# A change to a kernel

A Trainium2 kernel in raw Bass. Each change is traced through the code before it is run; then its result is given, and at the end why.

## The inputs

From the reference program:

~~~python
D_MODEL = 1024
BATCH = 1
SEQ = 512
DEPTH = 2
GRID_W = 64
CTX_LEN = 256
HEAD_DIM = 64
N_HEADS_A = 8
N_KV_A = 2
N_HEADS_B = 8
N_KV_B = 2
BRANCH_WIDTH = 512
CONV_K = 3
WINDOW = 128
Q_BLOCK = 128
N_BRANCH = 3
N_EXPERTS = 16
EXPERT_HIDDEN = 1024
CAPACITY_FACTOR = 2
ROPE_BASE = 10000.0
EPS = 1e-6
NEG_INF = -1e30
KV_A = N_KV_A * HEAD_DIM
KV_B = N_KV_B * HEAD_DIM
KV_END = 2 * KV_A + 2 * KV_B
OFF_QA = KV_END
OFF_QB = OFF_QA + N_HEADS_A * HEAD_DIM
OFF_CONV = OFF_QB + N_HEADS_B * HEAD_DIM
OFF_GATE = OFF_CONV + 3 * BRANCH_WIDTH
PROJ_WIDTH = OFF_GATE + N_BRANCH * D_MODEL
DEPTH_2 = 1
A_HEAD_DIM = 64
A_HEADS_PER_GROUP = 4
A_GROUPS = ((128, 1), (512, 4), (2048, 16))
A_HEADS = A_HEADS_PER_GROUP * len(A_GROUPS)
A_WIDTH = A_HEADS * A_HEAD_DIM
A_OUT = A_HEADS_PER_GROUP * A_HEAD_DIM
A_ROT_DIM = A_HEAD_DIM // 4
A_ROPE_THETA = 500000.0
B_HEADS = 8
B_NOPE = 64
B_ROPE = 32
B_QK = B_NOPE + B_ROPE
B_V = 64
B_Q_RANK = 512
B_KV_RANK = 256
B_ROPE_THETA = 10000.0
def setup_inputs(seed=0):
    out = dict(first_inputs(seed))
    for name, value in second_inputs(seed + 1).items():
        if name != "x":
            out[name + "_2"] = value
    return out
def setup_inputs(seed=0):
    import zlib
    import numpy as np
    out = dict(_drawn_inputs(seed))
    spreads = {}
    factors = {'g_mix': 3.532,
     'g_ffn': 4.627,
     'qg_a': 8.0,
     'kg_a': 8.0,
     'qg_b': 8.0,
     'kg_b': 8.0,
     'sink_b': 8.0,
     'b_gate_2': 64.0,
     'mla_q_norm_2': 22.68,
     'norm_mix_pre_2': 6.072,
     'mla_kv_norm_2': 8.0,
     'w_o_a_2': 3.127,
     'norm_mix_post_2': 8.0,
     'norm_mlp_pre_2': 8.0,
     'norm_mlp_post_2': 21.702}
    for name, (base, spread) in spreads.items():
        noise = np.random.default_rng([zlib.crc32(name.encode()), seed]).standard_normal(out[name].shape)
        drawn = base * np.exp(spread * noise) if base else spread * noise
        out[name] = __import__('jax').numpy.asarray(drawn.astype(out[name].dtype))
    for name, factor in factors.items():
        out[name] = (out[name] * factor).astype(out[name].dtype)
    return out
~~~

## The kernel

This version passes the check below. Parts that the changes do not touch are left out, as marked.

~~~python
from contextlib import ExitStack
import numpy as np
import concourse.bass as bass
from concourse import mybir
F32 = mybir.dt.float32
BF16 = mybir.dt.bfloat16
F32R = mybir.dt.float32r
U32 = mybir.dt.uint32
ALU = mybir.AluOpType
ACT = mybir.ActivationFunctionType
AX = mybir.AxisListType.X
D = 1024
# ... lines 13 to 15 left out
KD = 8
# ... lines 17 to 58 left out
    at, off = {}, 0
    for n, a in parts.items():
        at[n] = (off, a.shape[1])
# ... lines 62 to 71 left out
    def up(self, stage, *name):
        self.n += 1
        assert self.settled or (stage, name) not in self.value
        self.value[stage, name] = self.n
        return self.sem, 1
    def at(self, stage, *name):
        return self.sem, self.value[stage, name] if self.settled else 1
class Banks:
    def __init__(self, tiles):
        self.tiles, self.of, self.held = tiles, {}, {}
# ... lines 82 to 84 left out
    def take(self, key, *freed):
        tile, when = self.queue.pop(0)
        self.queue.append((tile, freed))
        self.of[key] = tile
        return tile, when
    def in_order(self):
        at = {id(tile): n for n, tile in enumerate(self.tiles)}
        self.queue.sort(key=lambda x: at[id(x[0])])
    def hold(self, key, *freed):
        tile, when = self.queue.pop(0)
        self.held[key] = (tile, freed)
        self.of[key] = tile
# ... lines 97 to 100 left out
    def then_inc(self, sem, by):
        return self
    def wait_ge(self, sem, value):
        return self
    def matmul(self, *a, **k):
        return self
# ... lines 107 to 112 left out
    def wait_ge(self, sem, value):
        if self.counts.get(id(sem), 0) < value:
            self.counts[id(sem)] = value
            self.e.wait_ge(sem, value)
# ... lines 117 to 132 left out
        self.tensor_copy, self.tensor_reduce, self.reciprocal = e.tensor_copy, e.tensor_reduce, e.reciprocal
        self.max, self.match_replace, self.memset, self.stream_shuffle = e.max, e.match_replace, e.memset, e.stream_shuffle
        self.max_index, self.transpose = e.max_index, e.transpose
class Weights:
    def __init__(self, key, slots):
        self.key, self.slots = key, slots
        self.pieces, self.units, self.n, self.unit, self.plain, self.heads = [], [], 0, {}, {}, set()
    def split(self, name, cols, *pieces):
        first, size = self.n, 0
        for srcs, many in pieces:
# ... lines 143 to 145 left out
        self.unit[name] = len(self.units)
# ... lines 147 to 152 left out
class Slots:
    def __init__(self, aps, sems, once=0, first=None):
        self.aps, self.sems, self.count, self.n, self.turn = aps, sems, [0] * len(sems), 0, len(aps) - once
        self.first = first or range(len(aps))
# ... lines 157 to 175 left out
def build(nc, I, cst, cmask, crope, at, out):
    ctx = ExitStack()
    with ctx:
        def sb(name, cols, dt=F32):
            return ctx.enter_context(nc.sbuf_tensor(name, [128, cols], dt))
        def sem(name):
            return ctx.enter_context(nc.semaphore(name))
        arena_at = -(-nc.sbuf_base // 32) * 32
        arena = sb("arena", 4 * 6144)
        AR = lambda a, n: arena[:, a:a + n]
        XT = AR(0, 6144).rearrange("p (k t) -> p k t", k=KD)
        R1, R2 = 12288, 18432
        tmp_at = -(-nc.sbuf_base // 32) * 32
        tmp = sb("tmp", 5632)
        C = sb("consts", cst.shape[1])
        K = lambda n: C[:, at[n][0]:at[n][0] + at[n][1]]
        MB = sb("maskb", NMASK, BF16)
        ones = sb("ones", 128)
        PT = sb("PT", 256)
        mod = sb("mod", 2 * 96)
# ... lines 196 to 198 left out
        eps = sb("eps", 1)
        wr = sb("wr", 256)
        sm = sb("sm", 64)
        aff = sb("aff", 192)
        ring = sb("ring", KEPT * SLOT)
        rows = tmp[:, 4864:5120]
        whole = ctx.enter_context(nc.psum_tensor("ps", [128, 4096], F32))
        bank = Banks([whole[:, 1024 * i:1024 * i + 1024] for i in range(4)])
# ... lines 207 to 209 left out
        s_c, s_m, s_x, s_r, s_out, s_rows, s_sk, s_cr = (
            sem(n) for n in ("s_c", "s_m", "s_x", "s_r", "s_out", "s_rows", "s_sk", "s_cr"))
# ... lines 212 to 225 left out
        p_pt, p_xt, p_mod, p_modt, dn, p_bo, p_n, a_hd, a_sc, a_tr, a_pv, p_br, p_rt, p_xs, e_in, e_tr, e_dn, e_cb, p_out = signals(
            "p_pt", "p_xt", "p_mod", "p_modt", "dn", "p_bo", "p_n", "a_hd", "a_sc", "a_tr", "a_pv", "p_br", "p_rt", "p_xs",
            "e_in", "e_tr", "e_dn", "e_cb", "p_out")
        c_st, c_mod, hi, c_xh, c_ev, c_sq, c_ln, c_ex, n_sq, n_ln, n_rs, a_ex, a_pt, a_rb, g_sg, r_act, c_xs, e_si, e_y, c_out = signals(
            "c_st", "c_mod", "hi", "c_xh", "c_ev", "c_sq", "c_ln", "c_ex", "n_sq", "n_ln", "n_rs", "a_ex", "a_pt", "a_rb", "g_sg",
            "r_act", "c_xs", "e_si", "e_y", "c_out")
        d_st, d_mod, d_md, lo, d_y, d_xl, d_sw, d_z, d_s, d_o, d_cv, a_rm, a_ng, a_su, a_rc, a_tl, a_ov, d_wg, d_xo, r_dve, e_hb, e_ht, e_st, d_lz, d_ff, d_an, d_out = signals(
            "d_st", "d_mod", "d_md", "lo", "d_y", "d_xl", "d_sw", "d_z", "d_s", "d_o", "d_cv", "a_rm", "a_ng", "a_su", "a_rc", "a_tl", "a_ov",
            "d_wg", "d_xo", "r_dve", "e_hb", "e_ht", "e_st", "d_lz", "d_ff", "d_an", "d_out")
        l_rc, l_na, l_ma, l_an = signals("l_rc", "l_na", "l_ma", "l_an")
# ... lines 236 to 245 left out
        def select_memory(l):
# ... lines 247 to 251 left out
            m.rows = m.stack.enter_context(nc.sbuf_tensor(f"rows{l}", [128, 1024 * n], F32))[:, :].rearrange("p (c d) -> p c d", c=n)
            return m
        def expert_memory(l):
            m = Mem()
            m.stack = ctx.enter_context(ExitStack())
            if l:
                m.hbuf = AR(10240, 2048)
                m.stack.enter_context(nc.sbuf_tensor("early1", [128, EARLY[1] * SLOT], F32))
# ... lines 260 to 264 left out
            m.stack.enter_context(nc.sbuf_tensor("apart", [128, 512], F32))
# ... lines 266 to 273 left out
        with nc.sbuf_tensor("ada", [128, 12288], F32) as ada:
# ... lines 275 to 291 left out
        QUERIES, MERGED1, RING1, EARLY1, CONVOLVED, HALF_MERGED, VALUES, STRIPS = (0, 1), 2, (3, 4, 5), range(6, 12), (12, 13), 14, 15, 16
        identb = MB[:, MI:MI + 128]
        ident = K("ident")
# ... lines 295 to 297 left out
        modv = mod[:, :].rearrange("p (l j w) -> p l j w", l=2, w=2)
        A1v = A1[:, :].rearrange("p (l m k w) -> p l m k w", l=2, m=2, w=2)
        MR0 = TR = tmp[:, 3840:4352]
        ACC = [tmp[:, 4352 + 512 * i:4864 + 512 * i] for i in (0, 1)]
        RS = tmp[:, 5376:5632].rearrange("p (s q w b) -> p s q w b", s=2, q=4, w=2)
# ... lines 303 to 305 left out
        sqr = [tmp[:, i * 768:(i + 1) * 768] for i in range(2)]
        rst = tmp[:, 1536:2304]
        raw2 = [tmp[:, 2304 + i * 768:3072 + i * 768] for i in range(2)]
        work = [tmp[:, i * 768:(i + 1) * 768] for i in range(5)]
        stat = [sm[:, 8 * i:8 * i + 8] for i in range(8)]
        xload = AR(R1, 6144).rearrange("p (c d) -> p c d", c=6)
        QO = AR(6144, 6144).rearrange("p (c t) -> p c t", c=8)
        MG = AR(R1, 6144).rearrange("p (c t) -> p c t", c=8)
        OC = AR(R2, 3072).rearrange("p (c t) -> p c t", c=4)
        KT = AR(R2 + 3072, 1536).rearrange("p (c t) -> p c t", c=2)
        VT = AR(R2 + 4608, 1536).rearrange("p (c d) -> p c d", c=6)
        XS0 = AR(R1, 3072).rearrange("p (b k c) -> p b k c", b=4, k=8)
        XS1 = AR(R1, 4096).rearrange("p (b k c) -> p b k c", b=4, k=8)
# ... lines 319 to 322 left out
        qol, ocl, brh = (nc.alloc_sbuf_tensor_at(n, [128, c], F32R, offset=arena_at + 4 * o)[:, :].rearrange("p (c t) -> p c t", t=T0)
                         for n, o, c in (("qol", 6144, 6144), ("ocl", R2, 3072), ("brh", R2 + 3072, 3072)))
        GX = gx[:, :].rearrange("p (g t) -> p g t", g=8)
        YX = [[[y[:, 1024 * j:1024 * j + 1024] for j in (0, 1)] for y in ys] for ys in ((y0, y1), (y2, y3))]
        LISTS = [[AR(R2 + 768 * i, 768) for i in range(4)], [AR(10240 + 512 * i, 512) for i in range(4)]]
        affT = aff[:, 0:96].rearrange("p (t e) -> p t e", t=6)
        TAKE, PICK = aff[:, 96:112].bitcast(U32), aff[:, 112:144]
# ... lines 330 to 335 stand in the diff
               **{(0, k): ADA_L[:, 1024 * (k - 3):1024 * (k - 3) + 1024] for k in range(3, 8)},
               **{(1, k): AR(6144 + 1024 * k, 1024) for k in range(6)},
               **{(1, k): ADA_H[:, 3072 + 1024 * (k - 6):3072 + 1024 * (k - 6) + 1024] for k in (6, 7)}}
        ORDER = {0: [(0, k) for k in range(5)], 1: [(0, k) for k in range(5, 8)] + [(1, k) for k in range(6)], 2: [(1, 6), (1, 7)]}
        PARTS = ((0,), (1,))
        def ada_columns(h, k):
# ... lines 342 to 350 left out
        def spread(groups, slots):
            tasks = iter([(g, c) for g in groups for c in range(5)])
            return {slot: [x for _, x in zip(range(many), tasks)] for slot, many in slots}
# ... lines 354 to 454 left out
        for i, of in enumerate(ES[1].sems):
# ... lines 456 to 463 left out
        def halves_of(X, u):
            first, last, cols, size = X.units[u]
# ... lines 466 to 468 left out
        def split_pieces(X, u):
            first, last = X.units[u][:2]
# ... lines 471 to 480 left out
        def act_high(e, X, u, only=None):
# ... lines 482 to 484 left out
            for q, (s, srcs, many, kind, what, arrived) in split_pieces(X, u)[slice(None) if only is None else slice(only, only + 1)]:
# ... lines 486 to 489 left out
                e.activation(in_heads(X, u, m.WH[:, o:o + many]), heads_of(X, u, halves.aps[s], many), ACT.Copy).then_inc(*hi.up(X.key, q))
        def dve_low(e, X, u, only=None):
# ... lines 492 to 499 left out
        def sp_dense(e, X, before, between={}):
# ... lines 501 to 509 left out
        def pe_linear3(e, X, name, M, T, key, *freed, low=None):
# ... lines 511 to 523 left out
            i.then_inc(*dn.up(X.key, u))
        def pe_values3(e, X, name, chunks, low, key, *freed, behind=None):
# ... lines 526 to 534 left out
            first = X.units[u][0]
            for k in range(KD):
                if k % 4 == 0:
                    e.wait_ge(*lo.at(X.key, first + k // 4))
# ... lines 539 to 544 left out
                if k == 3:
                    i.then_inc(*dn.up(X.key, u, "half"))
                if behind and k < KD - 1:
                    behind(k)
            i.then_inc(*dn.up(X.key, u))
        def aside(t, c):
            return t[:, 2 * c:2 * c + 2, 512:768]
        def act_aside(e, X, what, src, c):
            m = MD[int(X.key[1])]
            e.activation(aside(m.XH, c), src[:, c, 0:NX].rearrange("p (h t) -> p h t", h=2), ACT.Copy).then_inc(*c_xh.up(X.key, what, c))
# ... lines 555 to 559 left out
        def pe_aside(e, X, name, what, M, kn, o, last, key, *freed):
# ... lines 561 to 572 left out
            if last:
                i.then_inc(*dn.up(X.key, u))
            else:
                i.then_inc(*p_br.up(X.key, "aside", name, o))
        def pe_mod(e, part, ks):
# ... lines 578 to 589 left out
            if ks[-1] == KD - 1:
                i.then_inc(*p_mod.up("mod", part))
        def act_mod(e, part):
            e.wait_ge(*p_mod.at("mod", part))
            for h in PARTS[part]:
                e.activation(MR0[:, 256 * h:256 * h + 256], bank.of["mod"][:, 512 * h:512 * h + 256], ACT.Copy).then_inc(*c_mod.up("mod", h))
        def pe_modt(e, part):
            ps = bank.of["mod"]
            for h in PARTS[part]:
                e.wait_ge(*c_mod.at("mod", h))
# ... lines 600 to 602 left out
                i.then_inc(*p_modt.up("mod", 0, h))
            if part == len(PARTS) - 1:
                bank.back("mod")
        def dve_mod(e, part):
            for h in PARTS[part]:
                e.wait_ge(*p_modt.at("mod", 0, h))
# ... lines 609 to 618 left out
        def dve_gain(e, pair, many=2):
# ... lines 620 to 635 left out
                        e.tensor_scalar(ACC[w], src, csv[:, 0, w:w + 1], None, ALU.mult).then_inc(*d_md.up("mod", g, k, w))
# ... lines 637 to 651 left out
        def pe_fold(e, pair):
# ... lines 653 to 658 left out
            sums = RS[:, pair % 2, :, 0:many].rearrange("p q w (k g) -> p g q w k", g=4)
# ... lines 660 to 670 left out
            e.tensor_tensor(o, ps, b.unsqueeze(3).broadcast_to([128, 4, 4, many]), ALU.add).then_inc(*d_mod.up("mod", pair, 1))
            if n2 != 1:
                dve_gain(e, pair, many)
        def act_square(e, stage, k, src, T, bufs, total=None, seen=lambda t: t):
# ... lines 675 to 696 left out
        def act_square_tail(e, stage, k, many, src, T, bufs, total, seen=lambda t: t):
# ... lines 698 to 724 left out
        def pe_total(e, stage, kn, T, total, last):
            pe_norm_take(e, stage)
            ps = bank.of["norm", stage]
            e.wait_ge(*l_na.at(stage, kn - 2))
            for a, b in segs(T):
                e.matmul(ps[:, a:b], ones[:, :], total[:, a:b], start=True, stop=False)
            e.wait_ge(*n_sq.at(stage, kn - 1))
            for a, b in segs(T):
                i = e.matmul(ps[:, a:b], ones[:, :], last[:, a:b], start=False, stop=True)
            i.then_inc(*p_n.up(stage, kn - 1))
        def act_rstd(e, stage, kn, T, n):
            r = rst[:, 0:T]
            e.wait_ge(*p_n.at(stage, kn - 1))
            e.activation(r, bank.of["norm", stage][:, 0:T], ACT.Ln, bias=eps[:, 0:1], scale=1.0 / n).then_inc(*n_ln.up(stage))
            e.wait_ge(*n_ln.at(stage))
            e.activation(r, r, ACT.Exp, scale=-0.5).then_inc(*n_rs.up(stage))
# ... lines 741 to 797 left out
            e.tensor_copy(PT[:, 0:128], bank.of["bias"][:, 0:128]).then_inc(*d_st.up("st", "bias"))
# ... lines 799 to 814 left out
                e.tensor_copy(PT[:, 128:256], bank.of["rows"][:, 0:128]).then_inc(*d_st.up("st", "PT"))
        def dve_masks(e):
            e.wait_ge(s_sink, 16)
            e.tensor_scalar(less[:, :], sink[:, :], -1.0, None, ALU.mult).then_inc(*d_st.up("st", "less"))
            e.wait_ge(s_m, 16)
            e.tensor_copy(MB[:, :], AR(R2, NMASK)).then_inc(*d_st.up("st", "mask"))
# ... lines 821 to 865 left out
        def act_split_mod(e, l, k):
            m, X = MD[l], WX[l]
            for w, (a, b) in enumerate(segs(T0)):
                e.wait_ge(*d_y.at(X.key, k, w))
                e.activation(m.XH[:, k, a:b], raw2[k % 2][:, a:b], ACT.Identity,
                             bias=mcol(l, 0, k, w)).then_inc(*c_xh.up(X.key, "mod", k, w))
# ... lines 872 to 919 left out
        def dve_rope(e, stage, n, T, M, sin, dst, lo_, normed, swap=SWAP16):
# ... lines 921 to 1069 left out
        def dve_soft(e, A, i):
# ... lines 1071 to 1077 left out
            if s["sink"] is None:
                e.tensor_scalar(ng, mx, -s["scale"], None, ALU.mult).then_inc(*a_ng.up(A.stage, i))
            else:
                f = lambda t: t if s["U"] == 2 else t.rearrange("p (g b) -> p g b", g=2)
                less, sk = s["sink"]
                e.scalar_tensor_tensor(out=f(ng), in0=f(mx), scalar=-s["scale"], in1=less, op0=ALU.mult, op1=ALU.min).then_inc(*a_ng.up(A.stage, i))
                e.wait_ge(*a_ng.at(A.stage, i))
                e.tensor_tensor(f(A.small(i, 3)), f(ng), sk, ALU.add).then_inc(*a_ng.up(A.stage, i, "sink"))
        def act_soft(e, A, i):
# ... lines 1087 to 1094 left out
            if s["sink"] is not None:
                e.wait_ge(*a_ng.at(A.stage, i, "sink"))
                e.activation(A.small(i, 3), A.small(i, 3), ACT.Exp).then_inc(*a_ex.up(A.stage, i, "sink"))
        def dve_sums(e, A, i):
# ... lines 1099 to 1103 left out
            e.reciprocal(A.small(i, 0), A.small(i, 2)).then_inc(*a_rc.up(A.stage, i))
# ... lines 1105 to 1117 left out
        def act_turn(e, A, i):
# ... lines 1119 to 1123 left out
            e.activation(dst, src, ACT.Copy).then_inc(*a_pt.up(A.stage, i))
# ... lines 1125 to 1134 left out
        def pe_product(e, A, g):
            pv = A.groups[g]["pv"]
            first = A.ends[g - 1] + 1 if g else 0
# ... lines 1138 to 1153 left out
        def act_product(e, A, g):
# ... lines 1155 to 1157 left out
            e.activation(whole_product, turned.of[A.stage, "o", g], ACT.Copy).then_inc(*a_rb.up(A.stage, g))
# ... lines 1159 to 1293 left out
        def act_branch0(e, br, c):
            e.activation(brh[:, c, :], branch_source(br)[:, c, :], ACT.Copy).then_inc(*c_xh.up("x0", br, c))
# ... lines 1296 to 1299 left out
        def pe_branch0(e, br, d, dd, freed):
# ... lines 1301 to 1313 left out
            if dd:
                i.then_inc(*dn.up("x0", u))
            else:
                i.then_inc(*p_br.up("x0", "aside", ("b", br, d), 0))
        def branched(l, br, d):
            if d % 2:
                return dn.at(f"x{l}", WX[l].unit["b", br, d])
            return p_br.at(f"x{l}", "aside", ("b", br, d + 1), 0)
        def pe_merge(e, l):
# ... lines 1323 to 1334 left out
                                continue
                            pe_aside(e, X, ("b", br, d), br, 128, 4, 128 * dd, dd, (X.key, "b", br, d - 1 + dd),
                                     d_wg.at(X.key, t - 1 + dd))
            for d in range(KD):
                pe_linear3(e, X, ("o", d), 128, T, (X.key, "o", d), d_xo.at(X.key, d), low=(lambda k: d_xl.at(X.key, "out", k)) if d == 0 else None)
                if ("o", d) in FOLDS[l]:
# ... lines 1341 to 1347 stand in the diff
            if 0 in blocks:
                ps, when = bank.hold((f"e{l}", "lgp"), r_dve.at(f"e{l}", "lgp"))
                for w in when:
                    e.wait_ge(*w)
                e.wait_ge(*r_dve.at(f"e{l}", "wr"))
            ps = bank.of[f"e{l}", "lgp"]
            e.wait_ge(*d_xo.at(WX[l].key, blocks[-1]))
            for k in blocks:
                for w, (a, b) in enumerate(segs(T)):
                    o = 128 * w + 16 * k
                    i = e.matmul(ps[32 * (k % 4):32 * (k % 4) + 32, a:b], RW[:, o:o + 32], XT[:, k, a:b],
                                 start=k < 4, stop=k > 3, skip_group_check=True)
            if 7 in blocks:
                i.then_inc(*p_rt.up(f"e{l}", "lgp"))
                bank.back((f"e{l}", "lgp"))
        def act_merge(e, l):
            X = WX[l]
            T = T0 if l == 0 else NX
            for br in range(3):
                if br:
                    e.wait_ge(*dn.at(X.key, X.unit["b", br - 1, 7]))
# ... lines 1369 to 1373 left out
                for d in range(KD):
                    t = 8 * br + d
                    act_high(e, X, X.unit["g", br, d] + 1)
                    e.wait_ge(*dn.at(X.key, X.unit["g", br, d]))
# ... lines 1378 to 1382 left out
            e.wait_ge(*dn.at(X.key, X.unit["g", 2, 7]))
            for d in range(KD):
                e.wait_ge(*(l_ma.at(X.key, 16 + d)))
                e.activation(MD[l].XH[:, d, 0:T], MG[:, d, 0:T], ACT.Copy).then_inc(*c_xh.up(X.key, "out", d))
            for d in range(KD):
                act_high(e, X, X.unit["o", d] + 1)
                if d:
                    e.wait_ge(*d_xo.at(X.key, d - 1))
# ... lines 1391 to 1397 stand in the diff
            def weigh(br, d):
                t = 8 * br + d
                g = work[t % 5][:, 0:T]
                e.wait_ge(*g_sg.at(X.key, t))
                e.wait_ge(*branched(l, br, d))
# ... lines 1403 to 1431 left out
            e.wait_ge(s_r, 32)
            e.wait_ge(*dn.at(X.key, X.unit["b", 2, 7]))
            e.memset(RW[:, 128 * many:128 * many + 16], 0.0).then_inc(*r_dve.up(f"e{l}", "wr0"))
            e.wait_ge(*d_mod.at("mod", 3 * l + 2, "A"))
            for w in range(many):
                e.tensor_tensor(RW[:, 128 * w:128 * w + 128].rearrange("p (k e) -> p k e", e=16), wrv[:, l],
                                A1v[:, l, 1, :, w:w + 1].broadcast_to([128, 8, 16]), ALU.mult).then_inc(
                                    *r_dve.up(f"e{l}", *(("wr",) if w == many - 1 else ("wr", w))))
            for d in range(KD):
                dve_low(e, X, X.unit["o", d] + 1)
                e.wait_ge(*dn.at(X.key, X.unit["o", d]))
                for w, (a, b) in enumerate(segs(T)):
                    e.scalar_tensor_tensor(out=XT[:, d, a:b], in0=bank.of[X.key, "o", d][:, a:b], scalar=mcol(l, 2, d, w), in1=XT[:, d, a:b],
                                           op0=ALU.mult, op1=ALU.add).then_inc(*d_xo.up(X.key, *((d,) if b == T else (d, "x"))))
                for task in TASKS[l].get(("o", d), []):
# ... lines 1447 to 1452 stand in the diff
            for br in (1, 2):
                for d in range(KD):
                    t = 8 * br + d
                    e.wait_ge(*d_wg.at(X.key, t))
                    if br == 2:
                        e.wait_ge(*l_ma.at(X.key, t - 8))
                    e.tensor_tensor(MG[:, d, 0:T], MG[:, d, 0:T], work[t % 5][:, 0:T], ALU.add).then_inc(*l_ma.up(X.key, t))
            for k in range(1, KD - 1):
                pool_square(e, f"f{l}", k, T, sqr, tmp[:, 2304:3072])
        def choice(l):
            ntc = 6 - 2 * l
            sides = [(0, 512, 64, 0, 4)] + ([] if l else [(512, 768, 32, 4, 6)])
            return f"e{l}", T0 if l == 0 else NX, ntc, sides
        def pe_choice(e, l):
            st, T, ntc, sides = choice(l)
            L_, (BEST, FOUND, INDEX) = LISTS[l], FOUNDS[l]
            m = ME[l]
            def rows(c):
                ps, when = bank.take((st, "h2", c), r_act.at(st, "h2", c))
                for w in when:
                    e.wait_ge(*w)
# ... lines 1474 to 1504 stand in the diff
            e.wait_ge(*r_dve.at(st, "mu"))
            for a, b, cap, c0, c1 in sides:
                r = 8 * c0
                for j in range((c1 - c0) // 2):
# ... lines 1509 to 1516 stand in the diff
            e.wait_ge(*r_dve.at(st, "index"))
            if l == 0:
                e.matmul(ps[0:64, 0:16], INDEX[0:16, :], ident[0:16, 0:16], start=True, stop=True, skip_group_check=True)
            for n, of in enumerate((INDEX, BEST)):
                for j in (0, 1):
                    i = e.matmul(ps[64 * j:64 * j + 64, 16 + 8 * n:24 + 8 * n], of[0:16, :], ident[0:16, j:16:2],
                                 start=n == 0 and (l == 1 or j == 1), stop=True, skip_group_check=True)
            if l == 0:
                e.matmul(ps[64:96, 512:528], INDEX[32:48, 0:32], ident[32:48, 32:48], start=True, stop=True, skip_group_check=True)
                for n, of in enumerate((INDEX, BEST)):
                    for h in (0, 1):
                        for x in (0, 1):
                            r = 64 * h + 32 * x
                            i = e.matmul(ps[r:r + 32, 528 + 8 * n:536 + 8 * n], of[32:48, 0:32], ident[32:48, 32 + x:48:2],
                                         start=n == 0 and r != 64, stop=True, skip_group_check=True)
            i.then_inc(*p_rt.up(st, "ix"))
# ... lines 1533 to 1540 left out
        def pe_rows(e, l, n, half=0):
# ... lines 1542 to 1553 left out
            for j in range(4 if l else 8):
                if l:
                    i = e.transpose(tile[:, 128 * j:128 * j + 128], block_of(1, MO[1].taken[:, n % 4], 4 * half + j), ident)
                else:
                    i = e.transpose(tile[:, 128 * j:128 * j + 96], block_of(0, MO[0].taken[0:96, n % 2], j), ident[0:96, 0:96])
            i.then_inc(*p_xs.up(st, n, half))
        def act_rows(e, l, n, half=0):
# ... lines 1561 to 1567 left out
            for k in range(4 * half, 4 * half + 4) if l else range(KD):
                if l:
                    e.activation(XS1[:, n % 4, k], tile[:, 128 * (k % 4):128 * (k % 4) + 128], ACT.Identity, bias=RS1[:, 8 + k:9 + k],
                                 scale=RS1[:, k:k + 1]).then_inc(*c_xs.up(st, n, k))
                    continue
                for w, (a, b) in enumerate(((0, 64), (64, 96))):
                    e.activation(XS0[:, n % 4, k, a:b], tile[:, 128 * k + a:128 * k + b], ACT.Identity, bias=mcol(0, 3, k, w),
                                 scale=A1v[:, 0, 1, k, w:w + 1]).then_inc(*c_xs.up(st, n, *((k,) if w else (k, "x"))))
        def act_choice(e, l):
            st, T, ntc, sides = choice(l)
            m = ME[l]
# ... lines 1579 to 1590 stand in the diff
                e.wait_ge(*r_act.at(st, "h2", c))
                e.dma_start(h2d[l][128 * c:128 * c + 128, :], ME[l].rows[:, c]).then_inc(s_hs, 16)
        def dve_choice(e, l):
            st, T, ntc, sides = choice(l)
# ... lines 1595 to 1616 stand in the diff
                e.tensor_tensor(af[:, 4:6], lg[:, 4:6], wide_st[:, 4:6], ALU.subtract).then_inc(*r_dve.up(st, "af"))
                e.memset(L_[3][32:64, 0:192], 0.0).then_inc(*r_dve.up(st, "lists"))
            e.wait_ge(*r_dve.at(st, "af"))
            e.wait_ge(*r_act.at(st, "ex"))
            e.tensor_reduce(s1, af, AX, ALU.add).then_inc(*r_dve.up(st, "su"))
            e.wait_ge(*r_dve.at(st, "su"))
            e.reciprocal(s1, s1).then_inc(*r_dve.up(st, "over"))
            e.wait_ge(*r_dve.at(st, "over"))
            e.tensor_tensor(af, af, wide_st, ALU.mult).then_inc(*r_dve.up(st, "mu"))
            E, W0, W1, _ = L_
# ... lines 1627 to 1629 left out
            e.wait_ge(*p_rt.at(st, "E"))
            for a, b, cap, c0, c1 in sides:
                r = 8 * c0
                e.tensor_copy(E[r:r + 32, 0:(b - a) // 2], bank.of[st, "E"][r:r + 32, 0:(b - a) // 2]).then_inc(
                    *r_dve.up(st, *(("E",) if c1 == ntc else ("E", "x"))))
# ... lines 1635 to 1652 left out
            e.stream_shuffle(other[0:p, :], L_[3][0:p, 0:128], [(i + 16) % 32 for i in range(32)]).then_inc(*r_dve.up(st, "other"))
            e.wait_ge(*r_dve.at(st, "other"))
            for a, b, cap, c0, c1 in reversed(sides):
                name = () if c0 == 0 else ("c",)
                rows = slice(8 * c0, 8 * c0 + 16)
# ... lines 1658 to 1668 left out
            e.wait_ge(*p_rt.at(st, "ix"))
            ps = bank.of[st, "ix"]
            if l == 0:
                e.tensor_copy(TAKE[0:64, :], ps[0:64, 0:16]).then_inc(*r_dve.up(st, "take", "x"))
                e.tensor_scalar(TAKE[64:96, :], ps[64:96, 512:528], float(NX), None, ALU.add).then_inc(*r_dve.up(st, "take"))
                e.tensor_copy(PICK[:, 16:32], ps[:, 528:544]).then_inc(*r_dve.up(st, "pick", "c"))
            else:
                e.tensor_copy(TAKE[:, 0:8], ps[:, 16:24]).then_inc(*r_dve.up(st, "take"))
# ... lines 1677 to 1799 left out
        def act_turned(e):
            for k in range(KD):
                e.wait_ge(*d_xo.at("e1", 0, k))
                e.activation(XT[:, k, 0:512], TURN[k % 2], ACT.Copy).then_inc(*c_xs.up("e1", "turned", k))
# ... lines 1804 to 1925 left out
        def act_outer(e, l, p):
# ... lines 1927 to 1930 left out
            if l == 0:
                for h in (0, 1):
                    r = ctx_rows(p, h)
                    e.activation(YC[p // 2 % 2][0][r, 512 * h:512 * h + 512], pc[r, :], ACT.Copy,
                                 scale=PICK[r, 24 + p:25 + p]).then_inc(*e_y.up(st, p, "c", h))
# ... lines 1936 to 2049 left out
        gain, ssq, scale, over = tmp[:, 4096:5120], sm[:, 0:6], sm[:, 8:12], sm[:, 24:28]
# ... lines 2051 to 2112 left out
        def pe_second(e):
# ... lines 2114 to 2192 left out
            def down(f, c, ns):
                wh, wl = halves_of(X2, X2.unit["f2", f])
                ps = bank.of["acc", c]
                for p, (h, w) in enumerate(((x2.XH, wh), (x2.XH, wl), (x2.XL, wh))):
                    for n in ns:
                        i = e.matmul(ps[:, n:n + 512], ff_part(h, f)[c], w[:, 0, n:n + 512], start=f == 0 and p == 0, stop=f == 31 and p == 2,
                                     skip_group_check=True)
# ... lines 2200 to 2228 left out
        def act_second(e):
# ... lines 2230 to 2271 left out
            for hp in range(4):
                e.wait_ge(*p_br.at("x2", "kh", hp))
                for x in (0, 1):
                    e.activation(KH[0:64, 2 * hp + x, :], bank.of["x2", "kh", hp][HALF[x], 0:NX], ACT.Copy).then_inc(*c_ev.up("x2", "kh", hp, x))
                e.activation(KH[64:96, hp, :], KP[64:96, 0, :], ACT.Copy).then_inc(*c_ev.up("x2", "kp", hp))
            for c in range(4):
                e.wait_ge(*(p_br.at("x2", "vh", c) if c < 3 else p_br.at("x2", "ukv")))
                e.activation(VH[:, c, :], bank.of["x2", "vh", c][:, 0:512], ACT.Copy).then_inc(*c_ev.up("x2", "vh", c))
                e.activation(KH[64:96, 4 + c, :], KP[64:96, 0, :], ACT.Copy).then_inc(*c_ev.up("x2", "kp", 4 + c))
# ... lines 2281 to 2283 left out
            for br in (0, 1):
                if br:
                    e.wait_ge(*dn.at("x2", X2.unit["b", 0, 7]))
# ... lines 2287 to 2289 left out
                for d in range(KD):
                    t = 8 * br + d
                    act_high(e, X2, X2.unit["g", br, d] + 1)
                    e.wait_ge(*dn.at("x2", X2.unit["g", br, d]))
                    if t > 4:
                        e.wait_ge(*(d_wg.at("x2", t - 5) if t < 13 else l_ma.at("x2", t - 5)))
                    e.activation(work[t % 5][:, 0:NX], bank.of["x2", "g", t][:, 0:NX], ACT.Sigmoid, bias=colB(48 + t)).then_inc(*g_sg.up("x2", t))
                    if d % n == n - 1:
                        act_high(e, X2, X2.unit["b", br, d] + 1)
            e.wait_ge(*dn.at("x2", X2.unit["g", 1, 7]))
            for d in range(KD):
                e.wait_ge(*l_ma.at("x2", 8 + d))
                e.activation(x2.XH[:, d, 0:NX], MX[:, d, :], ACT.Copy).then_inc(*c_xh.up("out", d))
# ... lines 2303 to 2314 left out
            e.dma_start(gain, I["norm_mlp_post_2"].rearrange("(o n) -> o n", o=1).broadcast_to([128, D])).then_inc(s_sk, 16)
            act_split_gain(e, "ffgain")
            def ahead(f):
                e.wait_ge(*d_ff.at("ff", f))
                if f > 9:
                    e.wait_ge(*dn.at("x2", X2.unit["f2", f - 8]))
                elif f > 1:
                    e.wait_ge(*dn.at("x2", X2.unit["f1", 31]))
                e.activation(ff_tile(x2.XH, f), halved(FF[:, f, :], f), ACT.Copy).then_inc(*c_xh.up("ff", f))
            for f in range(32):
                act_high(e, X2, X2.unit["f1", f] + 1)
                e.wait_ge(*dn.at("x2", X2.unit["f1", f]))
# ... lines 2327 to 2329 left out
                if f == 0:
                    e.wait_ge(*p_out.at("back", 3))
                    e.activation(BACK[3], quarters(bank.of["back", 3]), ACT.Copy).then_inc(*c_out.up("fin", "back", 3))
# ... lines 2333 to 2338 left out
            e.activation(sm[:, 16:17], eps[:, 0:1], ACT.Sqrt, bias=eps[:, 0:1]).then_inc(*n_ln.up("set"))
            for c in range(3):
                e.wait_ge(*p_out.at("acc", c))
                e.activation(SQ[c], quarters(bank.of["acc", c]), ACT.Square, accum_out=ssq[:, c:c + 1]).then_inc(*n_sq.up("ne", c))
                e.wait_ge(*n_sq.at("ne", c))
                e.activation(scale[:, c:c + 1], ssq[:, c:c + 1], ACT.Sqrt, bias=eps[:, 0:1], scale=1.0 / D).then_inc(*n_ln.up("ne", c))
            for n in (0, 512):
                e.wait_ge(*p_out.at("acc", 3, n))
                e.activation(SQ[3][:, n // 256:n // 256 + 2], quarters(bank.of["acc", 3])[:, n // 256:n // 256 + 2], ACT.Square,
                             accum_out=ssq[:, 3 + n // 512:4 + n // 512]).then_inc(*n_sq.up("ne", 3, n))
                if n == 0:
                    e.wait_ge(*n_sq.at("ne", 3, 0))
                    e.activation(ssq[:, 5:6], ssq[:, 3:4], ACT.Identity, bias=eps[:, 0:1], scale=1.0 / D).then_inc(*n_ln.up("ne", 3, 0))
            e.wait_ge(*n_ln.at("ne", 3, 0))
            e.wait_ge(*n_sq.at("ne", 3, 512))
            e.activation(scale[:, 3:4], ssq[:, 4:5], ACT.Sqrt, bias=ssq[:, 5:6], scale=1.0 / D).then_inc(*n_ln.up("ne", 3))
        def dve_norm(e, stage, dst, kn, base):
            e.wait_ge(*n_rs.at(stage))
# ... lines 2357 to 2359 left out
        def dve_add_normed(e, sig, stage, src, base):
# ... lines 2361 to 2363 left out
            e.wait_ge(*n_rs.at(stage[0]))
# ... lines 2365 to 2373 left out
        def dve_second(e):
# ... lines 2375 to 2377 left out
            e.wait_ge(*n_rs.at("n2"))
# ... lines 2379 to 2405 left out
            for br in (0, 1):
# ... lines 2407 to 2409 left out
                for d in range(KD):
# ... lines 2411 to 2416 left out
                    for dd in range(d - n + 1, d + 1):
# ... lines 2418 to 2420 left out
                        e.wait_ge(*(dn.at("x2", X2.unit["b", br, d]) if dd == d else p_br.at("x2", "aside", ("b", br, d), 128 * (dd - d + n - 1))))
# ... lines 2422 to 2424 left out
            for d in range(KD):
                dve_low(e, X2, X2.unit["o", d] + 1)
                e.wait_ge(*dn.at("x2", X2.unit["o", d]))
# ... lines 2428 to 2432 left out
            e.wait_ge(*n_rs.at("nf"))
# ... lines 2434 to 2451 left out
            def inverse(c):
                e.wait_ge(*n_ln.at("ne", c))
                e.reciprocal(over[:, c:c + 1], scale[:, c:c + 1]).then_inc(*d_out.up("fin", "over", c))
                e.wait_ge(*d_out.at("fin", "over", c))
            part = lambda t, n: t[:, n // 256:n // 256 + 2]
            def gained(c):
                e.wait_ge(*n_sq.at("ne", c))
                e.tensor_tensor(OUT[c], quarters(bank.of["acc", c]), quarters(gain), ALU.mult).then_inc(*d_out.up("fin", "y", c))
            def gained_half(n):
                e.wait_ge(*n_sq.at("ne", 3, n))
# ... lines 2462 to 2537 left out
        def sp_experts(e, l):
            X = WX[l]
            last = {}
            for p, x in enumerate(X.pieces):
# ... lines 2542 to 2545 left out
                e.wait_ge(*free_of(X, last[2 * s + 1]))
            if l:
                e.wait_ge(*d_xl.at("x1", "out", KD - 1))
                sp_expert(e, l, MERGED1)
                sp_expert(e, l, HALF_MERGED)
# ... lines 2551 to 2565 stand in the diff
                    sp_expert(e, l, n)
            user = {x[0]: x[4] for name, x in EL[l][:used]}
            for n in range(used, len(EL[l])):
                s, freed = EL[l][n][1][0], EL[l][n][1][4]
                e.wait_ge(*user[s][0].at(*user[s][1:]))
                sp_expert(e, l, n)
# ... lines 2572 to 2589 left out
        def sp_program(e):
            sp_start(e)
            def mods_first(e, s):
# ... lines 2593 to 2596 left out
                if s == 5:
                    e.dma_start(AR(R2, NMASK), cmask).then_inc(s_m, 16)
                    for l in (0, 1):
                        e.dma_start(wrv[:, l], I["w_router"][l].rearrange("(k p) e -> p k e", p=128)).then_inc(s_r, 16)
# ... lines 2601 to 2610 left out
            first = lambda X, name: next(p for p, x in enumerate(X.pieces) if x[3:5] == ("split", X.units[X.unit[name]][0]))
# ... lines 2612 to 2614 left out
            def ropes(e):
                e.wait_ge(*d_xo.at("e1", 7, KD - 1))
                e.dma_start(AR(Z, 2048), crope[:, 0:2048]).then_inc(s_cr, 16)
# ... lines 2618 to 2660 left out
    c, at, masks, rope = constants()
# ... lines 2662 to 2669 left out
~~~

## The check

Each version is built for the chip and then run in the instruction-level simulator with its race detector on. The run must end, and the outputs must be finite and agree with the reference within bounds. A version can fail by a data race, a semaphore race, a deadlock, NaN or inf, wrong values, a read of memory that it has not written, or a refusal by the build. The simulator fills memory that was never written with NaN and refuses most reads of bytes that still belong to an earlier tile.

## Change 1, to the kernel above

~~~diff
--- before.py
+++ after.py
@@ -330,6 +330,7 @@
         FOUNDS = [(t[3][0:64, 0:64], t[3][0:64, 128:192].bitcast(U32), t[3][0:64, 64:128]) for t in LISTS]
         wrv = wr[:, :].rearrange("p (l k e) -> p l k e", l=2, k=8)
         ROUTES = AR(R2 + 3072, 272), tmp[:, 4864:5008]
+        BIAS_ROW = AR(R2 + 3440, 16), tmp[:, 5072:5088]
         RC = sm[:, 40:46]
         RS1 = sm[:, 48:64]
         ADA = {**{(0, k): ADA_H[:, 1024 * k:1024 * k + 1024] for k in range(3)},
@@ -1341,7 +1342,17 @@
                     pe_fold(e, FOLDS[l]["o", d])
                 if d == 5:
                     pe_router(e, l, range(4))
-            pe_total(e, f"f{l}", KD, T, tmp[:, 2304:3072], sqr[0])
+                    pe_bias_row(e, l)
+        def pe_bias_row(e, l):
+            st, many = f"e{l}", 2 - l
+            ps, when = bank.take((st, "bias row"), r_dve.at(st, "bias row"))
+            for w in when:
+                e.wait_ge(*w)
+            e.wait_ge(s_r, 32)
+            e.wait_ge(*d_mod.at("mod", 3 * l + 1, 1))
+            for k in range(KD):
+                i = e.matmul(ps[0:many, 0:16], modv[:, l, 24 + k, 0:many], wrv[:, l, k], start=k == 0, stop=k == KD - 1)
+            i.then_inc(*p_rt.up(st, "bias row"))
         def pe_router(e, l, blocks):
             RW = ROUTES[l]
             T = T0 if l == 0 else NX
@@ -1391,7 +1402,9 @@
                     act_square(e, f"f{l}", d - 1, XT[:, d - 1, 0:T], T, sqr, tmp[:, 2304:3072])
             e.wait_ge(*d_xo.at(X.key, KD - 1))
             act_square(e, f"f{l}", KD - 1, XT[:, KD - 1, 0:T], T, sqr, tmp[:, 2304:3072])
-            act_rstd(e, f"f{l}", KD, T, D)
+            columns = RC[:, 0:T // 128]
+            e.wait_ge(*p_n.at(f"f{l}", KD - 1))
+            e.activation(columns, bank.of[f"e{l}", "lg"][:, 512:512 + T // 128], ACT.Sqrt, bias=eps[:, 0:1], scale=1.0 / D).then_inc(*n_ln.up(f"f{l}"))
         def dve_merge(e, l):
             X = WX[l]
             T = T0 if l == 0 else NX
@@ -1447,6 +1460,9 @@
                     dve_mod_part(e, X, *task)
                 if ("o", d - 1) in FOLDS[l]:
                     dve_fold(e, FOLDS[l]["o", d - 1])
+                if d == 6:
+                    e.wait_ge(*p_rt.at(f"e{l}", "bias row"))
+                    e.tensor_copy(BIAS_ROW[l][0:many], bank.of[f"e{l}", "bias row"][0:many, 0:16]).then_inc(*r_dve.up(f"e{l}", "bias row"))
         def pool_merge(e, l):
             X = WX[l]
             T = T0 if l == 0 else NX
@@ -1474,31 +1490,30 @@
                 for k in range(KD):
                     i = e.transpose(ps[:, k * 128:(k + 1) * 128], XT[:, k, c * 128:(c + 1) * 128], ident)
                 i.then_inc(*p_rt.up(st, "h2", c))
-            pe_router(e, l, range(4, KD))
-            rows(0)
-            lg, when = bank.take((st, "lg"), r_dve.at(st, "af"))
+            lg, when = bank.take((st, "lg"), r_dve.at(st, "logits"))
             for w in when:
                 e.wait_ge(*w)
-            for k in range(KD):
-                for a, b, cap, c0, c1 in sides:
-                    e.matmul(lg[:, 16 * c0:16 * c1].rearrange("p (c e) -> p c e", e=16), modv[:, l, 24 + k, c0 // 4:c0 // 4 + 1].broadcast_to([128, 128]),
-                             wrv[:, l, k].unsqueeze(1).broadcast_to([128, c1 - c0, 16]), start=k == 0 and c0 == 0, stop=False,
-                             skip_group_check=True)
-            e.wait_ge(*n_rs.at(f"f{l}"))
-            for c in range(ntc):
-                i = e.matmul(lg[:, 512 + c:513 + c], rst[:, 128 * c:128 * c + 128], ident[:, 0:1], start=c == 0, stop=True, skip_group_check=True)
-            for n, of in enumerate((A1v[:, 1, 1, :, 0], modv[:, 1, 24:32, 0]) if l else ()):
-                for j in (0, 1):
-                    for h in (0, 1):
-                        o = 520 + 8 * n + j
-                        i = e.matmul(lg[64 * h:64 * h + 64, o:o + 7:2], ident[:, j:128:2], of[:, h:8:2], start=False, stop=True,
-                                     skip_group_check=True)
-            i.then_inc(*p_rt.up(st, "rc"))
+            def sums(src, first):
+                for c in range(ntc):
+                    i = e.matmul(lg[:, 512 + c:513 + c], src[:, 128 * c:128 * c + 128], ones[:, 0:1], start=first and c == 0, stop=not first,
+                                 skip_group_check=True)
+                return i
+            e.wait_ge(*l_na.at(f"f{l}", KD - 2))
+            sums(tmp[:, 2304:3072], True)
+            pe_router(e, l, range(4, KD))
+            e.wait_ge(*n_sq.at(f"f{l}", KD - 1))
+            sums(sqr[0], False).then_inc(*p_n.up(f"f{l}", KD - 1))
+            e.wait_ge(*r_dve.at(st, "bias row"))
+            for w, (a, b, cap, c0, c1) in enumerate(sides):
+                e.matmul(lg[:, 128 + 16 * c0:128 + 16 * c1].rearrange("p (c e) -> p c e", e=16), ident[0:2 - l, w:w + 1].broadcast_to([2 - l, 128]),
+                         BIAS_ROW[l][0:2 - l].unsqueeze(1).broadcast_to([2 - l, c1 - c0, 16]), start=w == 0, stop=True, skip_group_check=True)
             e.wait_ge(*r_dve.at(st, "lgp"))
             for c in range(ntc):
                 i = e.matmul(lg[:, 16 * c:16 * c + 16], L_[1][:, 128 * c:128 * c + 128], K("fold")[:, 0:16], start=False, stop=True, skip_group_check=True)
             i.then_inc(*p_rt.up(st, "lg"))
+            rows(0)
             rows(1)
+            rows(2)
             ps, when = bank.take((st, "E"), r_dve.at(st, "E"))
             for w in when:
                 e.wait_ge(*w)
@@ -1509,8 +1524,19 @@
                     o = 16 * c0 + 32 * j
                     i = e.matmul(ps[r:r + 32, 128 * j:128 * j + 128], aff[:, o:o + 32], ident, start=j == 0, stop=True, skip_group_check=True)
             i.then_inc(*p_rt.up(st, "E"))
-            for c in range(2, ntc):
+            for c in range(3, ntc):
                 rows(c)
+            if l:
+                ps, when = bank.take((st, "rows"), r_act.at(st, "rows"))
+                for w in when:
+                    e.wait_ge(*w)
+                for n, of in enumerate((A1v[:, 1, 1, :, 0], modv[:, 1, 24:32, 0])):
+                    for j in (0, 1):
+                        for h in (0, 1):
+                            o = 8 * n + j
+                            i = e.matmul(ps[64 * h:64 * h + 64, o:o + 7:2], ident[:, j:128:2], of[:, h:8:2], start=n == 0 and j == 0, stop=True,
+                                         skip_group_check=True)
+                i.then_inc(*p_rt.up(st, "rows"))
             ps, when = bank.take((st, "ix"), r_dve.at(st, "pick"))
             for w in when:
                 e.wait_ge(*w)
@@ -1579,12 +1605,16 @@
             def rows(c):
                 e.wait_ge(*p_rt.at(st, "h2", c))
                 e.activation(m.rows[:, c], bank.of[st, "h2", c][:, :], ACT.Copy, scale=RC[:, c:c + 1]).then_inc(*r_act.up(st, "h2", c))
+            e.activation(sm[:, 16:17], eps[:, 0:1], ACT.Exp).then_inc(*r_act.up(st, "set"))
             e.wait_ge(*r_dve.at(st, "rc"))
             rows(0)
             e.wait_ge(*r_dve.at(st, "af"))
             e.activation(aff[:, 0:16 * ntc], aff[:, 0:16 * ntc], ACT.Exp).then_inc(*r_act.up(st, "ex"))
             for c in range(1, ntc):
                 rows(c)
+            if l:
+                e.wait_ge(*p_rt.at(st, "rows"))
+                e.activation(RS1, bank.of[st, "rows"][:, 0:16], ACT.Copy).then_inc(*r_act.up(st, "rows"))
         def pool_choice(e, l):
             st, T, ntc, sides = choice(l)
             for c in range(ntc):
@@ -1595,22 +1625,26 @@
             L_, (BEST, FOUND, INDEX) = LISTS[l], FOUNDS[l]
             m = ME[l]
             n = 16 * ntc
-            e.wait_ge(*n_rs.at(f"f{l}"))
             e.wait_ge(*p_rt.at(st, "lgp"))
-            e.tensor_tensor(L_[1][:, 0:T], bank.of[st, "lgp"][:, 0:T], rst[:, 0:T], ALU.mult).then_inc(*r_dve.up(st, "lgp"))
-            e.wait_ge(*p_rt.at(st, "rc"))
-            e.tensor_copy(RC[:, 0:ntc], bank.of[st, "lg"][:, 512:512 + ntc]).then_inc(*r_dve.up(st, "rc"))
-            if l:
-                e.tensor_copy(RS1, bank.of[st, "lg"][:, 520:536]).then_inc(*r_dve.up(st, "rows"))
+            e.tensor_copy(L_[1][:, 0:T], bank.of[st, "lgp"][:, 0:T]).then_inc(*r_dve.up(st, "lgp"))
             s1 = sm[:, 32:32 + ntc]
-            lg = bank.of[st, "lg"][:, 0:n].rearrange("p (t e) -> p t e", e=16)
+            logits = L_[0][:, 256:256 + n]
+            lg = logits.rearrange("p (t e) -> p t e", e=16)
             af = affT[:, 0:ntc, :]
             wide_st = s1.unsqueeze(2).broadcast_to([128, ntc, 16])
+            e.wait_ge(*n_ln.at(f"f{l}"))
+            e.reciprocal(RC[:, 0:ntc], RC[:, 0:ntc]).then_inc(*r_dve.up(st, "rc"))
+            e.wait_ge(*r_dve.at(st, "rc"))
             e.wait_ge(*p_rt.at(st, "lg"))
+            e.tensor_tensor(lg, bank.of[st, "lg"][:, 0:n].rearrange("p (t e) -> p t e", e=16),
+                            RC[:, 0:ntc].unsqueeze(2).broadcast_to([128, ntc, 16]), ALU.mult).then_inc(*r_dve.up(st, "scaled"))
+            e.wait_ge(*r_dve.at(st, "scaled"))
+            e.tensor_tensor(logits, logits, bank.of[st, "lg"][:, 128:128 + n], ALU.add).then_inc(*r_dve.up(st, "logits"))
+            e.wait_ge(*r_dve.at(st, "logits"))
             e.tensor_reduce(s1, lg, AX, ALU.max).then_inc(*r_dve.up(st, "mx"))
             e.wait_ge(*r_dve.at(st, "mx"))
             paired = lambda t, how: t.rearrange(f"p ({how} e) -> p a b e", a=2, b=2)
-            e.tensor_tensor(paired(aff[:, 0:64], "b a"), paired(bank.of[st, "lg"][:, 0:64], "a b"),
+            e.tensor_tensor(paired(aff[:, 0:64], "b a"), paired(logits[:, 0:64], "a b"),
                             s1[:, 0:4].rearrange("p (a b) -> p a b", a=2).unsqueeze(3).broadcast_to([128, 2, 2, 16]),
                             ALU.subtract).then_inc(*r_dve.up(st, *(("af",) if l else ("af", "x"))))
             if l == 0:
@@ -2551,15 +2585,17 @@
                 for s in range(KEPT):
                     ring(s)
                     sp_expert(e, l, RING1[s])
-                e.wait_ge(*p_n.at(f"f{l}", KD - 1))
-                for n in EARLY1:
+                e.wait_ge(*dn.at(X.key, X.unit["o", KD - 1]))
+                for n, row in zip(EARLY1, (None, 1, 3)):
+                    if row:
+                        e.wait_ge(*r_act.at(f"e{l}", "h2", row))
                     sp_expert(e, l, n)
             else:
                 for n in range(used):
                     if n < KEPT:
                         ring(n)
                     elif n < KEPT + EARLY[l]:
-                        e.wait_ge(*p_n.at(f"f{l}", KD - 1))
+                        e.wait_ge(*dn.at(X.key, X.unit["o", KD - 1]))
                     else:
                         e.wait_ge(*p_rt.at(f"e{l}", "ix"))
                         e.wait_ge(s_g[1], 16)
~~~

### Trace

**Step 1. The diff, hunk by hunk.**
- `BIAS_ROW`: 16 columns at arena `R2 + 3440` (l=0) or tmp 5072 (l=1).
- `pe_merge`: `pe_total` for `f{l}` goes. `pe_bias_row` after d == 5 takes a PSUM tile, frees it on `r_dve "bias row"`, and raises `p_rt "bias row"`.
- `act_merge`: `act_rstd` becomes one Sqrt from "lg" columns 512.. into `RC`, raising `n_ln`.
- `dve_merge`: copy into `BIAS_ROW` at d == 6.
- `pe_choice`: "lg" is taken first, with sums at 512.., bias at 128.. and router at 0... The transposes move, and a "rows" tile is added for l=1.
- `act_choice`: dummy Exp into `sm[:,16:17]`; `RS1` is now written by ACT.
- `dve_choice`: plain copy of lgp, reciprocal of `RC`, scale and add into `L_[0][:,256:]`.
- `sp_experts`: early loads wait `dn` of o7; in l=1 two also wait for `r_act "h2"` 1 and 3.

**Step 2. Bias row values.** `modv[:, l, 24 + k, 0:many]` is [128, many] and `wrv[:, l, k]` is [128, 16], so the product is [2,16] for l=0 and [1,16] for l=1. k=0 starts and k=7 stops. The operands wait on `s_r` 32, the total of the two router loads, and on `d_mod (3l+1, 1)`. With 48 chunks per layer and three pairs, pair 3l+1 is chunks 16 to 31, which contains 24..31. The right wait is present.

**Step 3. Tile rotation.** The held lgp leaves three tiles. Without a fold, the takes run o5=A, bias=B, o6=C, o7=A, lg=B. Could bias and o6 wait on each other? DVE at d == 6 needs `dn` o6 and `p_rt "bias row"`, and both are issued by PE before o7. Even with a fold in between, the first reuse of B waits on a DVE copy that needs nothing PE issues later. No cycle is formed.

**Step 4. BIAS_ROW bytes.** For l=0, `ROUTES` ends at R2+3344 and `LISTS` at R2+3072, so R2+3440..3456 touches neither. It lies in the old `brh`. DVE waited `dn` of b,2,7 before its `RW` memset, so PE's reads of `brh` are over. For l=1, `ROUTES` ends at 5008 and `RS` begins at 5376; 5072..5088 does lie in `ACC[1]`. `ROUTES[1]` shares `ACC[1]` and is live over the same loop, but this does not prove the last columns idle. The task lines are not printed, so nothing further follows. PE reads only after `r_dve "bias row"`.

**Step 5. Sums of squares.** `lg[:, 512 + c]` gets `src` columns 128c..128c+127 as stationary against `ones[:, 0:1]`, one token per partition. Each tile has 1024 fp32 columns, which is two banks, so 512.. is the second bank. c=0 has start and clears that bank's bits; c=1..5 find clear bits and overwrite. The second call has no start and adds. The intervening router matmuls write the held tile, so no clear intrudes. The first source waits `l_na` 6, the second `n_sq` 7, which are the waits that `pe_total` used.

**Step 6. Logits bank.** Bias w=0 starts in the first bank at columns 128..191 for l=0; w=1 writes 192..223 without start. The `fold` matmuls write 0..95 without start. Does the missing start add stale data? The Trainium skill's PSUM page says that `first_mm` clears the bits of the whole 2 KiB bank, so these columns are clear and overwrite. `ident[0:2, w]` selects row w of `BIAS_ROW`, and K=1 for l=1 works likewise. The value is `RC * folded + bias`, algebraically the former logits.

**Step 7. Bank conflict of ACT and PE.** ACT reads 512..517 after `p_n`; meanwhile PE writes 128.. and 0.., which is the other bank. PE reuses the tile only after `r_dve "logits"`. DVE reached that after `n_ln`, so the ACT read is complete. The two DVE reads of the tile both follow `p_rt "lg"`. Closed by `e.wait_ge(*n_ln.at(f"f{l}"))`.

**Step 8. RC and removed waits.** ACT writes sqrt(mean+eps), DVE inverts in place after `n_ln`, and ACT's `rows` wait `r_dve "rc"`. The scale multiply also waits on "rc", then "scaled", then "logits". The removed `n_rs` wait had guarded `L_[1]`'s old contents indirectly. `p_rt "lgp"` follows `d_xo` 7 and hence all o matmuls and their ACT inputs, so that order survives. No printed user of `n_rs` for `f{l}` remains.

**Step 9. Logit buffer.** `E` occupies 256 columns. Logits occupy 256..351 of 768 (l=0) or 256..319 of 512 (l=1). `af` now reads this SBUF copy. Each DVE add has one PSUM input only, which is legal.

**Step 10. pe_choice order.** Takes after lg are rows 0, 1, 2, E. If rows(2) lands on lg's tile, it waits for `logits`, whose producers all precede it on PE. `rows` transposes follow `d_xo` 7, waited on inside `pe_router`. l=1 "rows": both j=0 halves start on separate quadrant pairs, and later writes use clear columns. Nothing is lost there.

**Step 11. RS1.** Formerly DVE wrote it and ACT's wait on `r_dve "af"` covered it. Now ACT writes it after h2 3, and `act_rows` reads it on ACT as scale and bias. Does a wait intervene? `act_rows` follows a PE transpose of gathered rows. The gather depends on h2 rows, not plainly on `r_act "rows"`. PE waits `r_act "rows"` when it recycles that tile, but which take does so depends on unprinted lines after "ix" and inside `back`. The opening waits of `act_rows` are unprinted too. In time, the store, choice and gather lie between, so a stale value is implausible; a formal race stays open.

**Step 12. SP.** `dn` o7 shows that WH, XH and XL have been read. Apart from `pool_merge` on Pool, the l=1 waits for h2 1 and 3 need PE, ACT and DVE only, so SP closes no cycle. The dummy Exp writes `sm[16]`, away from `RC` (40..45), `s1` (32..37) and `RS1` (48..63).

**Step 13. Weighing.** No certain fault was found. The riskiest new access is the ACT read of `RS1` after an ACT write; its closing line is not printed. The riskiest printed one, ACT's read of the sums, is closed by `p_n` and the `n_ln` wait before `logits`. The forecast is a pass, with a data race as the main alternative.

Verdict before the run: it passes the check (chance of passing: 69 in 100).

### Result

The version deadlocked.

~~~text
DeadlockException: Deadlock detected!
simulate(): machine quiescent with 61 timeline(s) still parked — deadlock:
  core 0 I-11797: parked on SemWait { wait: SyncWait { sync_type: semaphore, id: 125, ant_name: Some("s_w6"), wait_mode: sem_ge_imm, wait_value: Some(288), wait_reg: None }, receive_overhead_ns: 29 }
  core 0 I-19117: parked on SemWait { wait: SyncWait { sync_type: semaphore, id: 170, ant_name: Some("p_xs"), wait_mode: sem_ge_imm, wait_value: Some(20), wait_reg: None }, receive_overhead_ns: 8 }
[cut]
~~~

## Trying a fix

The first line printed is parked on `s_w6` for 288, which is 18 increments of 16, one per completed load. The second is parked on `p_xs` for 20. The list is cut, so their engines are not shown. `EARLY1` is `range(6, 12)`, six loads. `zip(EARLY1, (None, 1, 3))` stops at the shorter argument, so `sp_expert` runs for 6, 7 and 8 only; 9, 10 and 11 are never issued. The old `for n in EARLY1:` issued all six. With `KEPT` likely 3, load 9 belongs to `s_w6`, whose last increment never arrives; the `p_xs` wait is likely a consequence. The repair must supply six entries. Appending three `None` keeps the printed waits and places the restored loads after row 3. No other printed `zip` pairs such lists.

~~~diff
--- before.py
+++ after.py
@@ -2587,5 +2587,5 @@
                     sp_expert(e, l, RING1[s])
                 e.wait_ge(*dn.at(X.key, X.unit["o", KD - 1]))
-                for n, row in zip(EARLY1, (None, 1, 3)):
+                for n, row in zip(EARLY1, (None, 1, 3, None, None, None)):
                     if row:
                         e.wait_ge(*r_act.at(f"e{l}", "h2", row))
~~~

All six early loads are issued, in the old order, so the count on `s_w6` can be reached. The waits for `h2` 1 and 3 need no expert weights, so no cycle appears. A later fault may have been hidden, such as a race on bytes the restored loads overwrite after `dn` of o7. The run likely passed the first `act_rows` reads of `RS1` without a race report, which favours a pass. Chance of passing: 85 in 100.

The patched version passed the check.

The patched version passed the check, which confirms that the three dropped loads caused the deadlock; it was not run on a chip. The patch cures the fault. It keeps the waits for rows 1 and 3, and puts loads 9, 10 and 11 after row 3, a wait that they did not have before the change. In the try, `s_w6` for load 9, one increment per load, the reading of the `p_xs` wait and how far `act_rows` had come rest on left-out lines.

## Why change 1 failed

The deciding rule is Python's `zip`, read from the code: it stops at the shorter argument without an error. Before the change, plain iteration over `EARLY1` tied the number of loads to its length. A chip would hang too: the Trainium skill's "Debugging Trainium Hangs" page names unsatisfiable semaphore waits as a cause of kernel hangs.

The trace in hindsight. Step 12 missed the fault. It says the l=1 waits "need PE, ACT and DVE only, so SP closes no cycle". The patched version keeps those waits and ran to the end, so they close no cycle. But the step looked only for a cycle among waits and assumed the loop still made every trip. It never counted the trips or quoted the `zip` line. Step 1 had the same gap: "two also wait" describes the tuple and not the length of `EARLY1`. Both lengths are printed, so counting them would have settled the matter.

Step 11 left open a race on `RS1`, because the lines that would close it are not printed. The patched version has the same lines there, and its run reported no race. Step 13's "No certain fault was found" reports the search truly, but a certain fault was there to find, since the dropped loads do not depend on any schedule. Its forecast of a pass was wrong, and so was its choice of a data race as the main alternative.

To carry over. When a change pairs an existing loop's sequence with a second one through `zip`, count both lengths: the shorter one decides how many trips the loop makes, and a wait that counts on the increment of a dropped DMA can never be met unless another increment fills the count.
